# A change to a kernel

A Trainium2 kernel in raw Bass. Each change is traced through the code before it is run; then its result is given, and at the end why.

## The inputs

From the reference program:

~~~python
D_MODEL = 1024
BATCH = 1
SEQ = 256
DEPTH = 2
MEM_LEN = 256
BRANCH_WIDTH = D_MODEL // 2
N_BRANCH = 4
RWKV_HEAD_DIM = 64
RWKV_HEADS = BRANCH_WIDTH // RWKV_HEAD_DIM
RWKV_LORA = 64
RWKV_GN_EPS = 64e-5
MLA_NOPE = 64
MLA_ROPE = 32
MLA_V = 64
MLA_HEADS = BRANCH_WIDTH // MLA_V
MLA_Q_LORA = 3 * D_MODEL // 8
MLA_KV_LORA = D_MODEL // 4
ROPE_THETA = 10000.0
Q_BLOCK = 128
CONV_KERNEL = 31
XATTN_HEADS = 4
XATTN_HEAD_DIM = BRANCH_WIDTH // XATTN_HEADS
DEEPNORM_ALPHA = (2.0 * DEPTH) ** 0.25
DEEPNORM_BETA = (8.0 * DEPTH) ** -0.25
LN_EPS = 1e-5
RMS_EPS = 1e-6
MASK_VALUE = -1e30
RWKV_SHIFT_COLS = 3 * BRANCH_WIDTH + 2 * RWKV_LORA
SPLIT_SIZES = (
    RWKV_SHIFT_COLS, BRANCH_WIDTH,
    MLA_Q_LORA, MLA_KV_LORA, MLA_ROPE, BRANCH_WIDTH,
    2 * BRANCH_WIDTH, BRANCH_WIDTH,
    BRANCH_WIDTH, BRANCH_WIDTH,
    N_BRANCH * D_MODEL,
)
SPLIT_POINTS = tuple(int(s) for s in np.cumsum(SPLIT_SIZES)[:-1])
IN_COLS = int(sum(SPLIT_SIZES))
CTX_LEN = 256
def setup_inputs(seed=0):
    out = dict(first_inputs(seed))
    for name, value in second_inputs(seed + 1).items():
        if name != "x":
            out[name + "_2"] = value
    return out
def setup_inputs(seed=0):
    import zlib
    import numpy as np
    out = dict(_drawn_inputs(seed))
    spreads = {}
    factors = {'mem': 6.805,
     'b_gate': 8.0,
     'rwkv_w2': 8.0,
     'rwkv_a0': 8.0,
     'rwkv_a2': 2.935,
     'rwkv_k_k': 8.0,
     'rwkv_k_a': 8.0,
     'rwkv_lnx_g': 8.0,
     'rwkv_lnx_b': 8.0,
     'mla_q_norm': 8.0,
     'mla_w_uq': 4.362,
     'mla_kv_norm': 8.0,
     'mla_w_ukv': 3.08,
     'conv_b': 8.0,
     'conv_ln_g': 8.0,
     'conv_ln_b': 8.0,
     'xattn_w_mem_kv': 6.552,
     'b_mod_2': 2.957,
     'g_pre_2': 8.0,
     'g_post_2': 8.0,
     'na_rpb_2': 8.0,
     'swa_sink_2': 8.0}
    for name, (base, spread) in spreads.items():
        noise = np.random.default_rng([zlib.crc32(name.encode()), seed]).standard_normal(out[name].shape)
        drawn = base * np.exp(spread * noise) if base else spread * noise
        out[name] = __import__('jax').numpy.asarray(drawn.astype(out[name].dtype))
    for name, factor in factors.items():
        out[name] = (out[name] * factor).astype(out[name].dtype)
    return out
~~~

## The kernel

This version passes the check below. Parts that the changes do not touch are left out, as marked.

~~~python
import math
from contextlib import ExitStack
import numpy as np
import concourse.bass as bass
from concourse import mybir
F32 = mybir.dt.float32
F32R = mybir.dt.float32r
I32 = mybir.dt.int32
ALU = mybir.AluOpType
ACT = mybir.ActivationFunctionType
AX = mybir.AxisListType
P = 128
D = 1024
KD = D // P
T = 256
NT = T // P
DEPTH = 2
W = 512
# ... lines 19 to 22 left out
PAN = 2048
RING = 4
PANELS1 = 96
# ... lines 26 to 36 left out
def stream_of_a_layer():
# ... lines 38 to 47 left out
    feeds(*[("mem", n) for n in range(4)])
    for n in range(4):
        one(("mem", n))
# ... lines 51 to 118 left out
U_R, U_K, U_V, U_L = 18, 22, 26, 30
U_GR, U_GM, U_GC, U_GX = 32, 36, 40, 44
N_UNITS = 48
# ... lines 122 to 176 left out
def first_model(nc, io, x_tok, mod, early, out=None):
    with ExitStack() as ctx:
        def sb(name, shape, dt=F32):
            return ctx.enter_context(nc.sbuf_tensor("m1_" + name, shape, dt))
        con = early["con"]
        ring = sb("ring", [P, RING, PAN])
        hT = sb("hT", [P, N_UNITS, T])
# ... lines 184 to 188 left out
        memT = early["mem"][:, :].rearrange("p (k t) -> p k t", t=T)
# ... lines 190 to 199 left out
        ws = sb("ws", [P, 3, 2, PAN], F32R)
        xT_low = sb("xT_low", [P, KD, T], F32R)
        sb("work_rest", [P, 17 * T])
        bank = ctx.enter_context(nc.psum_tensor("m1_bank", [P, 8, 512], F32))
# ... lines 204 to 211 left out
        def A(i):
            return bank[:, 2 + i, :]
        ident = c("ident")
        eps6, eps5, eps_gn, eps_ln = (small[:, n:n + 1] for n in range(180, 184))
        ln_rows = hT[:, 20:28, :].rearrange("p u t -> p (u t)")
# ... lines 217 to 219 left out
        qf, kf, vm = units(16, 8), units(24, 8), wk(32, 4).rearrange("p (i c) -> p i c", c=W)
        rope_tmp = units(36, 8)
        lat_sq, lat_n = ext[:, 0:5, :], ext[:, 5:10, :]
        lat_std, lat_var, lat_tmp = hT[:, 4:6, :], hT[:, 6:8, :], ext[:, 0:2, :]
# ... lines 224 to 227 left out
        conv_sq = hT[:, U_CV:U_CV + 4, :]
# ... lines 229 to 233 left out
        Btm = hT[:, 14:18, :].rearrange("p u t -> p (u t)").rearrange("p (i c) -> p i c", c=W)
        Ktm = hT[:, 18:22, :].rearrange("p u t -> p (u t)").rearrange("p (i c) -> p i c", c=W)
        Vtm = hT[:, 22:26, :].rearrange("p u t -> p (u t)").rearrange("p (i c) -> p i c", c=W)
        bv = hT[:, 26:30, :]
        S = hT[:, 30:32, :].rearrange("p n (g v) -> p n g v", g=4)
        X = hT[:, 36:44, :].rearrange("p u t -> p (u t)").rearrange("p (i h s c) -> p i h s c", i=NT, h=HEADS, s=2)
# ... lines 240 to 245 left out
        UA, UV = wk(32, 2), wk(34, 2)
        MT = wk(36, 4).rearrange("p (c g k) -> p c g k", c=2, g=4)
        Y = hT[:, 44:48, :].rearrange("p u t -> p (u t)").rearrange("p (i c) -> p i c", c=W)
        Ysq = hT[:, 40:44, :].rearrange("p u t -> p (u t)")
        mg = hT[:, 0:8, :]
        def sgate(t):
            return hT[:, 8:12, :] if t % 2 == 0 else ext[:, 0:4, :]
# ... lines 253 to 274 stand in the diff
            sp.dma_start(x_tok[:, :, :], io["x"]).then_inc(s["x_in"], 16)
            sp.dma_start(ring[:, 2, :], io["panels1"][2, :, :]).then_inc(slot[2], 16)
            sp.dma_start(ring[:, 3, :], io["panels1"][3, :, :]).then_inc(slot[3], 16)
            sp.dma_start(cin[:, :, :].rearrange("p k s -> p (k s)"), io["c"]).then_inc(s["c_in"], 16)
            sp.dma_start(early["vec"][:, :], io["vec2"]).then_inc(early["loaded"], 16)
            with sp.Fori(1, DEPTH * PANELS1 // RING) as g:
                for p in range(RING):
                    sp.wait_ge(s["panel_used"], (g - 1) * RING + p + 1)
                    sp.dma_start(ring[:, p, :], io["panels1"][bass.ds(g * RING + p, 1), :, :]
                                 .rearrange("o p n -> p (o n)")).then_inc(slot[p], 16)
            sp.dma_start(early["mem"][:, :].rearrange("p (i d) -> p i d", d=D), io["ctx"]).then_inc(early["loaded"], 16)
            if out is not None:
                sp.wait_ge(s["layer_done"], DEPTH + 1)
                sp.dma_start(out[0, :, :].rearrange("(i p) d -> p i d", p=P), x_tok[:, :, :]).then_inc(s["out_st"], 16)
                sp.wait_ge(s["out_st"], 16)
        @block.gpsimd
        def _(pool):
            idle = small[:, 184:185]
            nc.gpsimd.memset(idle, 0.0)
            pool.drain()
            with pool.Fori(0, DEPTH) as l:
                for c_ in range(SPLITS):
                    pool.wait_ge(s["high_in"], l * SPLITS + c_ + 1)
                    nc.gpsimd.tensor_tensor(ws[:, c_ % 3, 1, :], ring[:, PANEL[("in", c_)] % RING, :],
                                            ws[:, c_ % 3, 0, :].bitcast(F32), ALU.subtract).then_inc(s["split_in"], 1)
                pool.wait_ge(s["panel_used"], l * PANELS1 + PANEL[("in", 23)] + 1)
                nc.gpsimd.tensor_tensor(xF[:, :, :], xT[:, :, :].bitcast(F32), xT_low[:, :, :].bitcast(F32), ALU.add)\
                    .then_inc(s["xF_in"], 1)
                pool.wait_ge(s["o_done"], 4 * l + 4)
                nc.gpsimd.tensor_tensor(idle, idle, idle, ALU.add)
                pool.drain()
                for rows, n in ((slice(0, 64), 1), (slice(0, 64), 3), (slice(64, 128), 0), (slice(64, 128), 2)):
                    nc.gpsimd.memset(AR[rows, :, :, n, :], 0.0).then_inc(s["zeros_in"], 1)
        @block.tensor
        def _(pe):
            mm = nc.tensor.matmul
            def transpose(out, in_):
                return nc.tensor.transpose(out, in_, ident)
# ... lines 313 to 319 stand in the diff
                    pe.wait_ge(bank_free[b], l * TURNS[b] + k + 1)
                    return bank[:, b, :]
                def mod_rows(w, h):
                    b, k = USE[("row", w)]
                    if h == 0:
                        free(("row", w))
                    out = bank[:, b, :]
                    for half in range(2):
                        wt = panel(("mod", 4 * w + 2 * h + half)).rearrange("p (k c) -> p k c", c=512)
# ... lines 329 to 331 left out
                        last.then_inc(s["panel_used"], 1)
                def mod_columns(w):
                    b, k = USE[("row", w)]
                    pe.wait_ge(bank_free[b], l * TURNS[b] + k + 2)
                    out = free(("col", w))[:, 0:16].rearrange("p (v u t) -> p v u t", v=2, u=4)
# ... lines 337 to 340 left out
                def gate(q, p):
                    w = panel(("gate", q, p)).rearrange("p (u k c) -> p u k c", u=2, k=KD)
                    out = free(("gate", q, p))
# ... lines 344 to 346 left out
                    last.then_inc(s["panel_used"], 1)
                def branch(q):
                    w = panel(("branch", q)).rearrange("p (u k c) -> p u k c", u=4, k=KW)
                    for u in range(4):
                        if u % 2 == 0:
                            out = free(("branch", q, u // 2))
# ... lines 353 to 355 left out
                        if u == 1:
                            last.then_inc(s["half_ps"], 1)
                    last.then_inc(s["panel_used"], 1)
                def unit_panel(out, w, rhs):
                    w = w.rearrange("p (u k c) -> p u k c", u=2, k=KD)
                    for u in range(2):
                        for k in range(KD):
                            last = mm(out[:, u * T:(u + 1) * T], w[:, u, k, :], rhs[:, k, :],
                                      start=(k == 0), stop=(k == KD - 1))
                    return last
# ... lines 366 to 372 stand in the diff
                            mm(dst, w[:, 0, u, k, :], xT_low[:, k, :], start=False, stop=False)
                            last = mm(dst, w[:, 1, u, k, :], xT[:, k, :], start=False, stop=(k == KD - 1))
                    return last
                def transpose_x(b0):
                    for i in range(NT):
                        for q in range(2):
                            for j in range(4):
                                last = transpose(A(b0 + 2 * i + q)[:, j * P:(j + 1) * P],
# ... lines 381 to 389 stand in the diff
                for n in range(2):
                    w = panel(("mem", 2 + n)).rearrange("p (k c) -> p k c", c=W)
                    for i in range(NT):
                        if n == 0:
                            free(("mem", 2 + i))
                        for k in range(4):
                            last = mm(bank[:, i, :], memT[:, 4 * n + k, i * P:(i + 1) * P], w[:, k, :],
                                      start=(n == 0 and k == 0), stop=(n == 1 and k == 3))
                    last.then_inc(s["panel_used"], 1)
                pe.wait_ge(s["xT_split"], 4 * l + 4)
                for n in range(24):
                    split_panel(n, free(("in", n))).then_inc(s["panel_used"], 1)
                    if n == 8:
                        pe.wait_ge(s["lat_sq_in"], l + 1)
# ... lines 404 to 407 left out
                        last.then_inc(s["lat_ps"], 1)
                    if n == 19:
                        pe.wait_ge(s["conv_acc"], l + 1)
                        for k in range(KW):
                            last = mm(A(0)[:, 0:T], c("ones"), conv[:, k, :], start=(k == 0), stop=(k == KW - 1))
                        last.then_inc(s["mean_ps"], 1)
                    if n == 21:
                        pe.wait_ge(s["csq_in"], l + 1)
                        for k in range(KW):
                            last = mm(A(1)[:, 0:T], c("ones"), conv_sq[:, k, :], start=(k == 0), stop=(k == KW - 1))
                        last.then_inc(s["var_ps"], 1)
                pe.wait_ge(s["lat_n_in"], l + 1)
                pe.wait_ge(s["var_in"], l + 1)
                w28, w29 = panel(("lat", 0)), panel(("lat", 1))
# ... lines 422 to 424 left out
                for h in range(HEADS):
# ... lines 426 to 428 left out
                    if h % 4 == 3:
                        last.then_inc(s["q_ps"], 1)
                    elif h == 6:
                        last.then_inc(s["panel_used"], 1)
                for h in range(HEADS):
                    if h == 4:
                        pe.wait_ge(s["q_sb"], 2 * l + 1)
                        pe.wait_ge(s["rope_in"], 2 * l + 1)
# ... lines 437 to 439 left out
                    if h % 4 == 3:
                        last.then_inc(s["k_ps"], 1)
                w = panel(("lat", 2))
                pe.wait_ge(s["q_sb"], 2 * l + 2)
                pe.wait_ge(s["rope_in"], 2 * l + 2)
                panel(("lat", 3))
                for i in range(NT):
                    for k in range(2):
                        last = mm(A(3 + i), lat_n[:, 3 + k, i * P:(i + 1) * P], w[:, k * W:(k + 1) * W],
                                  start=(k == 0), stop=(k == 1))
                        if i == 0 and k == 0:
                            last.then_inc(s["panel_used"], 1)
                last.then_inc(s["panel_used"], 2)
                for a in range(4):
                    i = a % 2
# ... lines 455 to 464 stand in the diff
                        else:
                            last = mm(out, hT[:, U_XQ + h, i * P:(i + 1) * P], kmT[:, h, :], start=True, stop=True)
                    last.then_inc(s["sc_ps"], 1)
                    if a == 0:
                        pe.wait_ge(s["c_act"], 1)
                        pe.wait_ge(s["xF_in"], l + 1)
                    mod_rows(a, 0)
# ... lines 472 to 487 left out
                    else:
                        if a == 0:
                            pe.wait_ge(s["conv_done"], l + 1)
# ... lines 491 to 554 left out
                def seen():
                    pe.sem_inc(s["blocks_seen"], 1)
# ... lines 557 to 563 left out
                for i in range(NT):
                    k = 2 * l + i
                    pe.wait_ge(s["st_in"], 4 * l + 2 * i + 1)
                    if i:
                        pe.wait_ge(s["y_in"], 2 * l + i)
# ... lines 569 to 600 left out
                    last.then_inc(s["rv_ps"], 1)
                    for q in range(2):
                        pe.wait_ge(pow_dve[q], k * dve_n[q] + 1)
                        pe.wait_ge(pow_act[q], k * act_n[q] + 1)
                        if q:
                            pe.wait_ge(s["rv_in"], k + 1)
# ... lines 607 to 656 left out
                    last.then_inc(s["mt_ps"], 1)
# ... lines 658 to 662 left out
                    last.then_inc(s["zt_ps"], 1)
                    def inputs(ch):
                        rows = halves[ch]
                        for h in range(HEADS):
                            at = slice(h * 64, (h + 1) * 64)
                            out_ = A(4 + ch)[64 * (h % 2):64 * (h % 2) + 64, (h // 2) * 64:(h // 2 + 1) * 64]
                            mm(out_, Btm[rows, i, at], UV[rows, at], start=h < 2, stop=False, skip_group_check=True)
                            mm(out_, Ktm[rows, i, at], Vtm[rows, i, at], start=False, stop=False, skip_group_check=True)
# ... lines 671 to 678 left out
                    pe.wait_ge(s["mt_in"], k + 1)
                    for ch in range(2):
                        n1 = 2 * i + ch
                        rows = slice(64 * ch, 64 * ch + 64)
                        pe.wait_ge(s["st_in"], 4 * l + n1 + 1)
                        if n1 < 3:
# ... lines 685 to 687 left out
                            mm(A(4 + ch)[:, 0:T], ident, S[:, n1 % 2, :, :].rearrange("p g v -> p (g v)"),
                               start=False, stop=True, skip_group_check=True).then_inc(s["st_ps"], 1)
                        if ch == 0:
                            pe.wait_ge(s["zt_in"], k + 1)
# ... lines 692 to 697 left out
                    last.then_inc(s["y_ps"], 1)
# ... lines 699 to 703 left out
                pe.wait_ge(s["yn_in"], l + 1)
                for i in range(NT):
                    for k in range(KW):
                        last = transpose(A(4 + k // 2)[:, (k % 2) * T + i * P:(k % 2) * T + (i + 1) * P],
                                         Y[:, i, k * P:(k + 1) * P])
                last.then_inc(s["yt_ps"], 1)
                gate(1, 1)
                mod_columns(8)
# ... lines 712 to 719 stand in the diff
                            for k in range(2):
                                last = mm(A(2 + 2 * i + hf), mg[:, 2 * n + k, i * P:(i + 1) * P],
                                          w[:, k, hf * 512:(hf + 1) * 512],
                                          start=(n == 0 and k == 0), stop=(n == 3 and k == 1))
                        if n == 3 and i == 0:
                            last.then_inc(s["out_ps"], 1)
                    last.then_inc(s["panel_used"], 1)
        @block.scalar
        def _(act):
# ... lines 729 to 734 stand in the diff
            act.wait_ge(s["c_in"], 16)
            a_(cact[:, :, 2:4], cin[:, :, :], ACT.Silu).then_inc(s["c_act"], 1)
            with act.Fori(0, DEPTH) as l:
                def used(name):
                    act.wait_ge(s["panel_used"], l * PANELS1 + PANEL[name] + 1)
                def mod_rows(w):
                    used(("mod", 4 * w + 3))
                    b = USE[("row", w)][0]
                    a_(mrow[:, w % 2, :], bank[:, b, :], ACT.Copy).then_inc(bank_free[b], 1)
                def mod_columns(w):
                    act.wait_ge(s["mcol_ps"], l * PAIRS + w + 1)
                    b = USE[("col", w)][0]
                    a_(mod[:, bass.ds(l * 144 + 16 * w, 16)], bank[:, b, 0:16], ACT.Copy).then_inc(bank_free[b], 1)
                def gate(q, p):
                    t = MERGE_ORDER.index(q)
                    if p == 0 and t >= 2:
                        act.wait_ge(s["merged"], 8 * l + t - 1)
                    used(("gate", q, p))
                    b = USE[("gate", q, p)][0]
                    for u in range(2):
                        at = q * 4 + p * 2 + u
                        last = a_(sgate(t)[:, 2 * p + u, :], bank[:, b, u * T:(u + 1) * T], ACT.Tanh,
                                  bias=half_b[:, at:at + 1], scale=0.5)
                    last.then_inc(bank_free[b], 1)
                    if p == 1:
                        act.drain()
# ... lines 761 to 767 stand in the diff
                    a_(kmT[:, 2 * n:2 * n + 2, :], bank[:, n, :].rearrange("p (u t) -> p u t", t=T),
                       ACT.Copy).then_inc(bank_free[n], 1)
                high(0)
                high(1)
                act.wait_ge(s["layer_done"], l + 1)
                act.dma_start(vec[:, :], io["vec1"][bass.ds(l, 1), :, :].rearrange("o p n -> p (o n)")).then_inc(s["vec_in"], 16)
                act.dma_start(lora[:, :], io["lora"][bass.ds(l, 1), :, :].rearrange("o p n -> p (o n)")).then_inc(s["vec_in"], 16)
                for n in range(4):
                    act.wait_ge(s["xT_ps"], 4 * l + n + 1)
                    i, q = n // 2, n % 2
                    a_(xT[:, 4 * q:4 * q + 4, i * P:(i + 1) * P],
                       A(n).rearrange("p (k t) -> p k t", t=P), ACT.Copy).then_inc(s["xT_sb"], 1)
                used(("mem", 3))
                for n in range(2):
                    a_(vmem[:, n, :], bank[:, n, :], ACT.Copy).then_inc(bank_free[n], 1)
                act.wait_ge(s["vec_in"], 32 * (l + 1))
                for n in range(24):
# ... lines 785 to 791 stand in the diff
                        a_(hT[:, U_CG:U_CG + 4, :], hT[:, U_CG:U_CG + 4, :], ACT.Sigmoid).then_inc(s["conv_sg"], 1)
                    if n == 6:
                        act.drain()
                        a_(lat_sq, hT[:, U_QL:U_QL + 5, :], ACT.Square).then_inc(s["lat_sq_in"], 1)
                    if n == 9:
                        act.wait_ge(s["conv_pad"], l + 1)
                        act.wait_ge(s["lat_ps"], l + 1)
                        for j, m in enumerate((384, 256)):
                            last = a_(lat_std[:, j, :], A(2)[:, j * T:(j + 1) * T], ACT.Sqrt, bias=eps6[:, :], scale=1.0 / m)
                        last.then_inc(s["lat_std"], 1)
                    if n == 20:
                        act.wait_ge(s["cen_in"], l + 1)
                        a_(conv_sq, conv, ACT.Square).then_inc(s["csq_in"], 1)
                    if n == 22:
                        act.wait_ge(s["var_ps"], l + 1)
                        a_(padded[:, 0, 0:T], A(1)[:, 0:T], ACT.Sqrt, bias=eps5[:, :], scale=1.0 / W).then_inc(s["cstd_in"], 1)
                for n in range(2):
                    act.wait_ge(s["q_ps"], 2 * l + n + 1)
                    for j in range(2):
                        last = a_(qf[0:64, 4 * n + 2 * j:4 * n + 2 * j + 2, :],
                                  A(1 + 2 * n + j)[0:64, :].rearrange("p (h t) -> p h t", t=T), ACT.Copy)
                    last.then_inc(s["q_sb"], 1)
                act.wait_ge(s["cnorm"], l + 1)
                for k in range(KW):
                    last = a_(conv[:, k, :], conv[:, k, :], ACT.Silu, bias=v("conv_ln_b", k), scale=v("conv_ln_g", k))
                last.then_inc(s["conv_act"], 1)
# ... lines 818 to 825 stand in the diff
                last.then_inc(s["v_sb"], 1)
                for a in range(4):
                    nh = 8 if a < 2 else 4
                    sc = 1.0 if a < 2 else 128 ** -0.5
                    act.wait_ge(s["sm_in"], 4 * l + a + 1)
                    for h in range(nh):
                        if a < 2 and h == 4:
                            if a == 0:
# ... lines 834 to 846 left out
                    for b in range(nh // 2):
                        step = 2 if a == 0 else 1
                        last = a_(probT[:, 4 * b:4 * b + 4:step, :], A(b).rearrange("p (b q) -> p b q", q=P)[:, ::step, :], ACT.Copy)
# ... lines 850 to 876 left out
                for n, dst in enumerate((Btm, Ktm, Vtm)):
                    act.wait_ge(s["tm_ps"], 4 * l + n + 1)
                    for i in range(NT):
                        last = a_(dst[:, i, :], A((2 * n) % 4 + i), ACT.Copy)
                    last.then_inc(s["tm_in"], 1)
                act.wait_ge(s["tm_ps"], 4 * l + 4)
                for par in range(2):
                    last = a_(X[:, :, par::2, 0, :], A(2 + par).rearrange("p (i g c) -> p i g c", i=NT, g=4), ACT.Copy)
# ... lines 885 to 887 left out
                for i in range(NT):
# ... lines 889 to 894 left out
                    for q in range(2):
                        act.wait_ge(pow_ps[q], k * 9 + 1)
                        a_(NT2[:, hs[q], :], blocks4(A(3 * q + 1)), ACT.Copy).then_inc(pow_act[q], 1)
                    act.wait_ge(s["rv_ps"], k + 1)
                    a_(X[:, i, :, 1, :], A(5).rearrange("p (h c) -> p h c", c=64), ACT.Copy).then_inc(s["rv_in"], 1)
                    for q in range(2):
                        act.wait_ge(pow_ps[q], k * 9 + 2)
                        a_(mats(0, 2, 3)[:, :, hs[q], :], bank[:, 2 + 3 * q:4 + 3 * q, 0:4 * CHUNK].rearrange("p b (h t) -> p b h t", t=CHUNK),
                           ACT.Copy).then_inc(pow_act[q], 1)
                    for q in range(2):
                        act.wait_ge(pow_ps[q], k * 9 + 3)
                        a_(N2[:, hs[q], :], blocks4(A(3 * q)), ACT.Copy).then_inc(pow_act[q], 1)
# ... lines 907 to 910 left out
                    for level in range(2):
                        for q in range(2):
                            act.wait_ge(pow_ps[q], k * 9 + 5 + 2 * level)
                            a_(Tr[:, hs[q], :], blocks4(A(3 * q)), ACT.Copy).then_inc(pow_act[q], 1)
                    act.wait_ge(pow_ps[0], k * 9 + 9)
                    a_(UX[:, :, 0:4, :], A(0).rearrange("p (h s c) -> p s h c", h=4, s=2), ACT.Copy).then_inc(pow_act[0], 1)
                    gate(0, i)
                    act.wait_ge(s["y_ps"], k + 1)
                    a_(Y[:, i, :], A(3), ACT.Copy).then_inc(s["y_in"], 1)
                    if i == 0:
                        mod_columns(6)
                act.wait_ge(s["ystd_req"], 2 * l + 1)
                a_(Ysq, Y[:, :, :].rearrange("p i c -> p (i c)"), ACT.Square).then_inc(s["ysq_in"], 1)
                act.wait_ge(s["ystd_req"], 2 * l + 2)
                a_(small[:, 48:64], small[:, 32:48], ACT.Sqrt, bias=eps_gn[:, :], scale=1.0 / 64).then_inc(s["ystd_in"], 1)
                gate(1, 0)
                mod_rows(8)
                act.wait_ge(s["yt_ps"], l + 1)
# ... lines 929 to 931 left out
                last.then_inc(s["yaff_in"], 1)
                gate(1, 1)
                mod_columns(8)
                act.wait_ge(s["rw_done"], l + 1)
                act.dma_start(ln_rows, io["ln_rows"][bass.ds(l, 1), :].partition_broadcast(P)).then_inc(s["rows_in"], 16)
                act.wait_ge(s["ln_var"], l + 1)
                a_(small[:, 70:72], small[:, 68:70], ACT.Sqrt, bias=eps_ln[:, :]).then_inc(s["ln_std"], 1)
        @block.vector
        def _(dve):
# ... lines 941 to 946 left out
            dve.sem_inc(s["layer_done"], 1)
# ... lines 948 to 967 left out
            dve.sem_inc(s["ang_in"], 1)
# ... lines 969 to 974 left out
            with dve.Fori(0, DEPTH) as l:
                for n in range(4):
                    dve.wait_ge(s["xT_sb"], 4 * l + n + 1)
                    i, q = n // 2, n % 2
                    at = (slice(0, P), slice(4 * q, 4 * q + 4), slice(i * P, (i + 1) * P))
                    V.tensor_tensor(xT_low[at], A(n).rearrange("p (k t) -> p k t", t=P), xT[at].bitcast(F32),
                                    ALU.subtract).then_inc(s["xT_split"], 1)
                def merge(q):
                    t = MERGE_ORDER.index(q)
                    u0 = 4 * (q % 2)
                    dve.wait_ge(s["sig_in"], 8 * l + t + 1)
                    for j in range(2):
                        if j == 0:
                            dve.wait_ge(s["half_ps"], 8 * l + t + 1)
                        else:
                            dve.wait_ge(s["panel_used"], l * PANELS1 + PANEL[("branch", q)] + 1)
# ... lines 991 to 998 left out
                    dve.sem_inc(s["merged"], 1)
                dve.wait_ge(s["vec_in"], 32 * (l + 1))
                V.tensor_scalar(half_b[:, :], vec[:, VEC1["b_gate"]:VEC1["b_gate"] + 32], 0.5, None, ALU.mult).then_inc(s["half_in"], 1)
                dve.wait_ge(s["conv_sg"], l + 1)
                V.memset(padded[:, :, 0:CONV_K - 1], 0.0)
                V.tensor_tensor(padded[:, :, CONV_K - 1:], hT[:, U_CV:U_CV + 4, :], hT[:, U_CG:U_CG + 4, :], ALU.mult)\
                    .then_inc(s["conv_pad"], 1)
# ... lines 1006 to 1011 left out
                with dve.Fori(1, CONV_K - 1) as tap:
                    for k in range(KW):
                        V.scalar_tensor_tensor(tap_sum(k), padded[:, k, bass.ds(tap, T)],
                                               vec[:, bass.ds(tap * KW + (VEC1["conv_w"] + k), 1)], tap_sum(k),
# ... lines 1016 to 1021 left out
                dve.sem_inc(s["conv_acc"], 1)
                dve.wait_ge(s["lat_std"], l + 1)
                for j, n in enumerate((384, 256)):
                    V.tensor_scalar(lat_var[:, j, :], A(2)[:, j * T:(j + 1) * T], 1.0 / n, 1e-6, ALU.mult, ALU.add)
                V.reciprocal(lat_std, lat_std)
                refine(dve, V, lat_std, lat_var, lat_tmp)
                for j in range(5):
                    g = v("q_norm", j) if j < 3 else v("kv_norm", j - 3)
                    last = V.scalar_tensor_tensor(lat_n[:, j, :], hT[:, U_QL + j, :], g, lat_std[:, j // 3, :],
                                                  ALU.mult, ALU.mult)
                last.then_inc(s["lat_n_in"], 1)
                dve.wait_ge(s["mean_ps"], l + 1)
# ... lines 1034 to 1036 left out
                last.then_inc(s["cen_in"], 1)
                dve.wait_ge(s["cstd_in"], l + 1)
                V.tensor_scalar(padded[:, 2, 0:T], A(1)[:, 0:T], 1.0 / W, 1e-5, ALU.mult, ALU.add).then_inc(s["var_in"], 1)
                V.reciprocal(padded[:, 1, 0:T], padded[:, 0, 0:T])
                refine(dve, V, padded[:, 1, 0:T], padded[:, 2, 0:T], padded[:, 3, 0:T])
                V.tensor_tensor(conv, conv, over_heads(padded[:, 1, 0:T], KW), ALU.mult).then_inc(s["cnorm"], 1)
                dve.wait_ge(s["panel_used"], l * PANELS1 + PANEL[("in", 23)] + 1)
                lo, hi = slice(64, 96), slice(96, 128)
                V.tensor_tensor(kpe_tmp[lo, 0, :], hT[hi, U_PE, :], sinb[hi, :], ALU.mult)
                V.tensor_tensor(kpe_tmp[lo, 1, :], hT[lo, U_PE, :], cosb[lo, :], ALU.mult)
# ... lines 1047 to 1049 left out
                V.tensor_copy(kf[lo, :, :], over_heads(kpe_tmp[lo, 0, :], HEADS)).then_inc(s["kpe_in"], 1)
                for n in range(2):
                    dve.wait_ge(s["q_ps"], 2 * l + n + 1)
# ... lines 1053 to 1061 left out
                    V.tensor_tensor(qf[lo, hs, :], qf[lo, hs, :], rope_tmp[lo, hs, :], ALU.add).then_inc(s["rope_in"], 1)
                dve.wait_ge(s["conv_act"], l + 1)
                V.tensor_tensor(brT[:, 8:12, :], conv, hT[:, U_GC:U_GC + 4, :], ALU.mult).then_inc(s["conv_done"], 1)
                for a in range(4):
# ... lines 1066 to 1091 left out
                    V.tensor_tensor(brT[:, b0:b0 + 4, i * P:(i + 1) * P], A(4).rearrange("p (c q) -> p c q", q=P),
                                    hT[:, gu:gu + 4, i * P:(i + 1) * P], ALU.mult).then_inc(s["o_done"], 1)
                n13 = M_L + 1
                V.tensor_tensor(pm[:, :, 1:T], hT[:, U_R:U_R + n13, 0:T - 1], hT[:, U_R:U_R + n13, 1:T], ALU.subtract)
                V.tensor_scalar(pm[:, :, 0:1], hT[:, U_R:U_R + n13, 0:1], -1.0, None, ALU.mult)
                dve.drain()
                for u in [M_L] + list(range(M_L)):
                    last = V.scalar_tensor_tensor(pm[:, u, :], pm[:, u, :], v("mu", u), hT[:, U_R + u, :], ALU.mult, ALU.add)
# ... lines 1100 to 1163 left out
                dve.wait_ge(s["zeros_in"], 4 * (l + 1))
# ... lines 1165 to 1167 left out
                dve.sem_inc(s["rwkv_f"], 1)
# ... lines 1169 to 1171 left out
                dve.sem_inc(s["rk_in"], 1)
# ... lines 1173 to 1179 left out
                dve.sem_inc(s["st_in"], 1)
# ... lines 1181 to 1184 left out
                for i in range(NT):
# ... lines 1186 to 1221 left out
                    dve.wait_ge(s["mt_ps"], k + 1)
                    for ch in range(2 if i == 0 else 1):
                        last = V.tensor_tensor(MT[:, ch, :, :], four(A(1 + ch)), over_heads(c("head_ones"), 4), ALU.mult)
                    last.then_inc(s["mt_in"], 1)
                    dve.wait_ge(s["zt_ps"], k + 1)
# ... lines 1227 to 1231 left out
                    last.then_inc(s["zt_in"], 1)
                    for ch in range(2):
                        n1 = 2 * i + ch
                        if n1 < 3:
                            dve.wait_ge(s["st_ps"], 3 * l + n1 + 1)
                            V.tensor_tensor(S[:, (n1 + 1) % 2, :, :], A(4 + ch)[:, 0:T].rearrange("p (g v) -> p g v", g=4),
                                            Pend[:, :, n1:n1 + 1].broadcast_to([P, 4, 64]), ALU.mult).then_inc(s["st_in"], 1)
                dve.wait_ge(s["y_in"], 2 * l + 2)
# ... lines 1240 to 1244 left out
                V.tensor_tensor(Y3, Y3, small[:, 32:48].unsqueeze(2).broadcast_to([P, 16, 64]), ALU.subtract).then_inc(s["ystd_req"], 1)
                dve.wait_ge(s["ysq_in"], l + 1)
                V.tensor_reduce(small[:, 32:48], Ysq.rearrange("p (h c) -> p h c", c=64), AX.X, ALU.add).then_inc(s["ystd_req"], 1)
                dve.wait_ge(s["ystd_in"], l + 1)
# ... lines 1249 to 1251 left out
                V.tensor_tensor(Y3, Y3, small[:, 48:64].unsqueeze(2).broadcast_to([P, 16, 64]), ALU.mult).then_inc(s["yn_in"], 1)
                dve.wait_ge(s["yaff_in"], l + 1)
                V.tensor_tensor(brT[:, 0:4, :], brT[:, 0:4, :], bv, ALU.add)
                dve.drain()
                V.tensor_tensor(brT[:, 0:4, :], brT[:, 0:4, :], hT[:, U_GR:U_GR + 4, :], ALU.mult)
                dve.drain()
                dve.sem_inc(s["rw_done"], 1)
# ... lines 1259 to 1261 left out
                for i in range(NT):
                    if i == 0:
                        dve.wait_ge(s["out_ps"], l + 1)
                    else:
                        dve.wait_ge(s["panel_used"], l * PANELS1 + PANELS1)
# ... lines 1267 to 1279 left out
                dve.sem_inc(s["ln_var"], 1)
# ... lines 1281 to 1284 left out
                dve.wait_ge(s["ln_std"], l + 1)
# ... lines 1286 to 1292 left out
                dve.sem_inc(s["layer_done"], 1)
                dve.sem_inc(s["x_in"], 1)
# ... lines 1295 to 1305 left out
def layout_first(inp):
    panels = np.zeros((DEPTH * PANELS1, P, PAN), np.float32)
# ... lines 1308 to 1311 left out
    for l in range(DEPTH):
        rw, rg, ql, kvl, pe, mg, cu, cg, xq, xg, merge = np.split(inp["w_in"][l], splits, axis=1)
# ... lines 1314 to 1318 left out
        for n, panel in enumerate(panels_of_units(blocks(w), 2)):
            place(("in", n), panel)
        kv = inp["xattn_w_mem_kv"][l]
        for n, panel in enumerate([*panels_of_units(blocks(kv[:, :W]), 2), *rows_panels(kv[:, W:], 4)]):
# ... lines 1323 to 1328 left out
        for n, panel in enumerate(np.concatenate([uq, uk], axis=1).reshape(P, 2, PAN).transpose(1, 0, 2)):
# ... lines 1330 to 1342 left out
        for n, panel in enumerate(rows_panels(inp["w_out"][l], 2)):
# ... lines 1344 to 1356 left out
def first_io(t):
    io = dict(t)
# ... lines 1359 to 1407 left out
def second_model(nc, io, x_tok, mod, early, out):
    with ExitStack() as ctx:
        def sb(name, shape, dt=F32):
            return ctx.enter_context(nc.sbuf_tensor("m2_" + name, shape, dt))
        con = sb("con", [P, NCON2])
        vec, ctx_tok = early["vec"], early["mem"][:, :].rearrange("p (i d) -> p i d", d=D)
        ring = sb("ring", [P, 2, PAN])
# ... lines 1415 to 1430 left out
        bank = ctx.enter_context(nc.psum_tensor("m2_bank", [P, 8, 512], F32))
# ... lines 1432 to 1447 left out
        slot = [s["slot0"], s["slot1"]]
# ... lines 1449 to 1461 left out
        def _(sp):
# ... lines 1463 to 1470 left out
            def panels(g0, g1):
                with sp.Fori(g0, g1) as g:
                    for p in range(2):
                        sp.wait_ge(s["split_in"], (g - 1) * 2 + p + 1)
                        sp.dma_start(ring[:, p, :], io["panels2"][bass.ds(g * 2 + p, 1), :, :]
                                     .rearrange("o p n -> p (o n)")).then_inc(slot[p], 16)
            for p in range(2):
                sp.dma_start(ring[:, p, :], io["panels2"][p, :, :]).then_inc(slot[p], 16)
            sp.dma_start(con[:, :], io["con2"]).then_inc(s["tables"], 16)
            biases(0)
            for l in range(1, DEPTH):
                g0, g1 = ((l - 1) * PANELS2) // 2, ((l - 1) * PANELS2 + AT_OUT + 5) // 2
                panels(max(g0, 1), g1)
                sp.wait_ge(s["mx_in"], 24 * l)
                biases(l)
            panels(g1, SHARED // 2 + 1)
            for n in range(SHARED // 2 * 2 + 2, DEPTH * PANELS2):
                sp.wait_ge(s["split_in"], n - 1)
                if n - 1 > SHARED:
                    sp.wait_ge(s["split_dve"], n - 1 - SHARED)
                sp.dma_start(ring[:, n % 2, :], io["panels2"][n, :, :]).then_inc(slot[n % 2], 16)
            for i in range(NT):
                sp.wait_ge(s["x_new"], NEW_X[-1] - NT + i + 1)
                sp.dma_start(out[0, i * P:(i + 1) * P, :], x_tok[:, i, :]).then_inc(s["out_st"], 16)
            sp.wait_ge(s["out_st"], 16 * NT)
        @block.gpsimd
        def _(pool):
# ... lines 1498 to 1500 left out
            def split(p):
                nc.gpsimd.tensor_scalar(ws[:, p, 0, :], ring[:, p, :], 1.0, 0.0, ALU.mult, ALU.add)
                pool.drain()
                nc.gpsimd.tensor_tensor(ws[:, p, 1, :], ring[:, p, :], ws[:, p, 0, :].bitcast(F32), ALU.subtract)\
                    .then_inc(s["split_in"], 1)
            for p in range(2):
                pool.wait_ge(slot[p], 16)
                split(p)
            def come(p, loads, used):
                pool.wait_ge(slot[p], loads * 16)
# ... lines 1511 to 1513 left out
            def split_half(p):
                nc.gpsimd.tensor_scalar(ws[:, p, 0, :], ring[:, p, :], 1.0, 0.0, ALU.mult, ALU.add).then_inc(s["high_in"], 1)
                pool.drain()
                nc.gpsimd.tensor_tensor(ws[:, p, 1, 0:PAN // 2], ring[:, p, 0:PAN // 2],
                                        ws[:, p, 0, 0:PAN // 2].bitcast(F32), ALU.subtract).then_inc(s["split_in"], 1)
# ... lines 1519 to 1546 left out
            for l in range(DEPTH):
# ... lines 1548 to 1550 left out
                for n in range(first, first + (24 if l < DEPTH - 1 else 12)):
# ... lines 1552 to 1555 left out
                    if low <= n < low + 8:
                        last = split_piece(out_panel % 2, n - low)
                        if n == low + 7:
                            last.then_inc(s["split_in"], 1)
# ... lines 1560 to 1570 left out
        def _(pe):
# ... lines 1572 to 1600 left out
            def lead(e, n0, second):
                def split(p):
                    pe.wait_ge(s["split_in"], n0 + p + 1)
# ... lines 1604 to 1620 left out
            def unit_panel(b, b0, tokens):
                w = ws[:, b, :, :].rearrange("p h (u k c) -> p h u k c", u=2, k=KD)
                for u in range(2):
                    for k in range(KD):
                        last = parts(bank[:, b0 + u, 0:tokens[u]], w[:, 0, u, k, :], w[:, 1, u, k, :],
                                     aT[:, k, 0:tokens[u]], aT_low[:, k, 0:tokens[u]], k == 0, k == KD - 1)
                return last
            def hidden(n0, e, f, tokens):
# ... lines 1629 to 1631 left out
                with pe.Fori(1, FF // 2) as g:
                    for p in range(2):
                        pe.wait_ge(s["split_in"], g * 2 + (n0 + p + 1))
# ... lines 1635 to 1637 left out
                        unit_panel((n0 + p) % 2, 2 * p, (tokens, tokens)).then_inc(s["used"], 1)
# ... lines 1639 to 1649 left out
            def last_panels(n, a, a_low, tiles, chunk=None):
                w = [ws[:, (n + j) % 2, :, :].rearrange("p h (k c) -> p h k c", k=2) for j in range(2)]
                def ready(j):
                    pe.wait_ge(s["split_in"], n + j + 1)
# ... lines 1654 to 1676 left out
            def hidden_out(n0, e, f, tiles):
                def one(m, g, start=False):
                    w = ws[:, (n0 + m) % 2, :, :].rearrange("p h (k c) -> p h k c", k=2)
                    pe.wait_ge(s["split_in"], g * 2 + (n0 + m + 1))
# ... lines 1681 to 1707 left out
            for l in range(DEPTH):
# ... lines 1709 to 1713 left out
                for n in range(2, 8):
                    pe.wait_ge(s["split_in"], n0 + n + 1)
# ... lines 1716 to 1719 left out
                    unit_panel((n0 + n) % 2, 2 * (n % 2), tokens).then_inc(s["used"], 1)
# ... lines 1721 to 1741 left out
                def fourier(st):
                    for ch in range(2):
                        out_ = bank[:, 6 + st, ch * T:(ch + 1) * T]
# ... lines 1745 to 2229 left out
def layout_second(inp):
    panels = np.zeros((DEPTH * PANELS2, P, PAN), np.float32)
# ... lines 2232 to 2259 left out
def program(nc, io, out):
    with ExitStack() as ctx:
        x_tok = ctx.enter_context(nc.sbuf_tensor("x_tok", [P, NT, D], F32))
        mod = ctx.enter_context(nc.sbuf_tensor("mod", [P, DEPTH * 9 * KD * 2], F32))
        early = {"vec": ctx.enter_context(nc.sbuf_tensor("m2_vec", [P, NVEC2], F32)),
                 "con": ctx.enter_context(nc.sbuf_tensor("m1_con", [P, NCON], F32)),
                 "mem": ctx.enter_context(nc.sbuf_tensor("memT_ctx", [P, NT * D], F32)),
                 "loaded": ctx.enter_context(nc.semaphore("m2_loaded"))}
        first_model(nc, io, x_tok, mod, early)
        second_model(nc, io, x_tok, mod, early, out)
def kernel(**inputs):
# ... lines 2271 to 2276 left out
    io = {name: nc.dram_tensor("in_" + name, a.shape, mybir.dt.from_np(a.dtype), kind="ExternalInput").ap()
# ... lines 2278 to 2282 left out
~~~

## The check

Each version is built for the chip and then run in the instruction-level simulator with its race detector on. The run must end, and the outputs must be finite and agree with the reference within bounds. A version can fail by a data race, a semaphore race, a deadlock, NaN or inf, wrong values, a read of memory that it has not written, or a refusal by the build. The simulator fills memory that was never written with NaN and refuses most reads of bytes that still belong to an earlier tile.

## Change 1, to the kernel above

~~~diff
--- before.py
+++ after.py
@@ -253,22 +253,26 @@
         yln = hT[:, 12:20, :].rearrange("p u t -> p (u t)").rearrange("p (i c) -> p i c", c=D)
         s = {n: ctx.enter_context(nc.semaphore("m1_" + n)) for n in (
             "slot0 slot1 slot2 slot3 loaded c_in c_act mcol_ps vec_in half_in rows_in x_in out_st panel_used bank_free0 bank_free1 "
-            "xT_ps xT_sb xT_split high_in split_in branches_read mem_in out_ps conv_h conv_pad conv_sg conv_acc mean_ps cen_in csq_in var_ps "
+            "xT_ps xT_sb xT_split high_in split_in branches_read mem_in mem2_in first_in out_ps conv_h conv_pad conv_sg conv_acc mean_ps cen_in csq_in var_ps "
             "cstd_in cnorm conv_act conv_done lat_sq_in lat_ps lat_std lat_n_in q_ps k_ps v_ps q_sb rope_in v_sb kpe_in "
             "sc_ps sm_in exp_in p_in pt_ps pt_sb o_ps o_done ang_in trig_in mixed tanh_in wa_ps wa_in "
             "kk_in ksq_in knorm_ps knorm_in rwkv_f tm_ps tm_in rk_in bonus_ps prod_ps prod_in pow_ps0 pow_ps1 blocks_seen pow_dve0 pow_dve1 pow_act0 pow_act1 "
             "rv_ps rv_in mt_ps mt_in zt_ps zt_in y_ps y_in st_ps st_in ysq_in ystd_req ystd_in yn_in yt_ps yaff_in rw_done sig_in proj_ps merged "
-            "wout_ps half_ps zeros_in xF_in var_in ln_var ln_std layer_done").split()}
+            "wout_ps half_ps zeros_in k_sb xF_in var_in ln_var ln_std layer_done").split()}
         slot = [s["slot0"], s["slot1"], s["slot2"], s["slot3"]]
         pow_ps, pow_dve, pow_act = ([s[n + "0"], s[n + "1"]] for n in ("pow_ps", "pow_dve", "pow_act"))
         bank_free = [s["bank_free0"], s["bank_free1"]]
         dve_n, act_n = (8, 9), (6, 5)
         block = ctx.enter_context(nc.Block())
         SPLITS = 24
+        def landed(n, l):
+            return l * (PANELS1 // RING * 16) + ((n // RING + 1) * 16 + (16 if n % RING == 0 else 0))
         @block.sync
         def _(sp):
-            sp.dma_start(memT[:, :, :], io["memT"]).then_inc(s["mem_in"], 16)
-            sp.dma_start(ring[:, 0, :], io["panels1"][0, :, :]).then_inc(slot[0], 16)
+            sp.dma_start(memT[:, 0:KD // 2, :], io["memT"][:, 0:KD // 2, :]).then_inc(s["mem_in"], 16)
+            sp.dma_start(ring[:, 0, 0:PAN // 2], io["panels1"][0, :, 0:PAN // 2]).then_inc(s["first_in"], 16)
+            sp.dma_start(memT[:, KD // 2:, :], io["memT"][:, KD // 2:, :]).then_inc(s["mem2_in"], 16)
+            sp.dma_start(ring[:, 0, PAN // 2:], io["panels1"][0, :, PAN // 2:]).then_inc(slot[0], 16)
             sp.dma_start(ring[:, 1, :], io["panels1"][1, :, :]).then_inc(slot[1], 16)
             sp.dma_start(cosb[:, :].bitcast(I32), io["positions"]).then_inc(s["loaded"], 16)
             sp.dma_start(con[:, :], io["con"]).then_inc(s["loaded"], 16)
@@ -313,7 +317,7 @@
             with pe.Fori(0, DEPTH) as l:
                 def panel(name):
                     n = PANEL[name]
-                    pe.wait_ge(slot[n % RING], (l * (PANELS1 // RING) + n // RING + 1) * 16)
+                    pe.wait_ge(slot[n % RING], landed(n, l))
                     return ring[:, n % RING, :]
                 def free(name):
                     b, k = USE[name]
@@ -366,7 +370,7 @@
                 def split_panel(c_, out):
                     pe.wait_ge(s["split_in"], l * SPLITS + c_ + 1)
                     w = ws[:, c_ % 3, :, :].rearrange("p h (u k c) -> p h u k c", u=2, k=KD)
-                    for u in range(2):
+                    for u in range(1 if c_ == U_L // 2 else 2):
                         for k in range(KD):
                             dst = out[:, u * T:(u + 1) * T]
                             mm(dst, w[:, 0, u, k, :], xT[:, k, :], start=(k == 0), stop=False)
@@ -381,9 +385,19 @@
                                                  x_tok[:, i, (4 * q + j) * P:(4 * q + j + 1) * P])
                             last.then_inc(s["xT_ps"], 1)
                 pe.wait_ge(s["mem_in"], 16)
-                for n in range(2):
-                    w = panel(("mem", n))
-                    unit_panel(free(("mem", n)), w, memT).then_inc(s["panel_used"], 1)
+                pe.wait_ge(s["first_in"], 16)
+                pe.wait_ge(slot[0], l * (PANELS1 // RING * 16 + 16) + 16)
+                w = ring[:, 0, :].rearrange("p (u k c) -> p u k c", u=2, k=KD)
+                out_ = free(("mem", 0))
+                for u in range(2):
+                    if u == 1:
+                        panel(("mem", 0))
+                    for k in range(KD):
+                        if u == 0 and k == KD // 2:
+                            pe.wait_ge(s["mem2_in"], 16)
+                        last = mm(out_[:, u * T:(u + 1) * T], w[:, u, k, :], memT[:, k, :], start=(k == 0), stop=(k == KD - 1))
+                last.then_inc(s["panel_used"], 1)
+                unit_panel(free(("mem", 1)), panel(("mem", 1)), memT).then_inc(s["panel_used"], 1)
                 pe.wait_ge(s["loaded"], 32)
                 pe.wait_ge(s["x_in"], l + 16)
                 transpose_x(0)
@@ -455,10 +469,12 @@
                     if a == 0:
                         pe.wait_ge(s["rope_in"], 2 * l + 2)
                         pe.wait_ge(s["kpe_in"], l + 1)
-                        pe.wait_ge(s["v_sb"], l + 1)
+                        pe.wait_ge(s["k_sb"], 2 * l + 2)
                     nh = 8 if a < 2 else 4
                     keys = P if a == 0 else T
                     for h in range(nh):
+                        if a == 0 and h == 6:
+                            pe.wait_ge(s["v_sb"], l + 1)
                         out = A(h // 2)[:, (h % 2) * T:(h % 2) * T + keys]
                         if a < 2:
                             last = mm(out, qf[0:96, h, i * P:(i + 1) * P], kf[0:96, h, 0:keys], start=True, stop=True)
@@ -712,8 +728,8 @@
                 pe.wait_ge(s["rw_done"], l + 1)
                 branch(0)
                 branch(1)
-                pe.wait_ge(s["merged"], 8 * (l + 1))
                 for n in range(4):
+                    pe.wait_ge(s["merged"], 8 * l + (7 if n < 2 else 8))
                     w = panel(("out", n)).rearrange("p (k c) -> p k c", c=D)
                     for i in range(NT):
                         for hf in range(2):
@@ -729,6 +745,7 @@
             a_ = nc.scalar.activation
             act.sem_inc(bank_free[0], 1)
             act.sem_inc(bank_free[1], 1)
+            act.sem_inc(slot[0], 16)
             act.wait_ge(s["ang_in"], 1)
             a_(sinb[64:128, :], sinb[64:128, :], ACT.Sin)
             a_(cosb[64:128, :], cosb[64:128, :], ACT.Sin).then_inc(s["trig_in"], 1)
@@ -761,7 +778,7 @@
                         act.sem_inc(s["sig_in"], 1)
                 def high(c_):
                     n = PANEL[("in", c_)]
-                    act.wait_ge(slot[n % RING], (l * (PANELS1 // RING) + n // RING + 1) * 16)
+                    act.wait_ge(slot[n % RING], landed(n, l))
                     a_(ws[:, c_ % 3, 0, :], ring[:, n % RING, :], ACT.Copy).then_inc(s["high_in"], 1)
                 for n in range(2):
                     used(("mem", n))
@@ -785,7 +802,8 @@
                     if n + 2 < 24:
                         high(n + 2)
                     used(("in", n))
-                    a_(hT[:, 2 * n:2 * n + 2, :], bank[:, n % 2, :].rearrange("p (u t) -> p u t", t=T),
+                    units_in = 1 if n == U_L // 2 else 2
+                    a_(hT[:, 2 * n:2 * n + units_in, :], bank[:, n % 2, 0:units_in * T].rearrange("p (u t) -> p u t", t=T),
                        ACT.Copy if n < 16 else ACT.Silu).then_inc(bank_free[n % 2], 1)
                     if 2 * n + 2 == U_CG + 4:
                         act.drain()
@@ -818,8 +836,9 @@
                 for n in range(2):
                     act.wait_ge(s["k_ps"], 2 * l + n + 1)
                     for j in range(2):
-                        a_(kf[0:64, 4 * n + 2 * j:4 * n + 2 * j + 2, :],
-                           A(((5, 0), (1, 2))[n][j])[0:64, :].rearrange("p (h t) -> p h t", t=T), ACT.Copy)
+                        last = a_(kf[0:64, 4 * n + 2 * j:4 * n + 2 * j + 2, :],
+                                  A(((5, 0), (1, 2))[n][j])[0:64, :].rearrange("p (h t) -> p h t", t=T), ACT.Copy)
+                    last.then_inc(s["k_sb"], 1)
                 used(("lat", 3))
                 for i in range(NT):
                     last = a_(vm[:, i, :], A(3 + i), ACT.Copy)
~~~

### Trace

1. The hunks, in order.
- Semaphores `mem2_in`, `first_in` and `k_sb` are added. `landed(n, l)` gives the slot thresholds, with 16 extra when n % 4 == 0.
- Sync: memT and ring slot 0 are each loaded in two halves, on `mem_in`, `first_in`, `mem2_in` and `slot[0]`.
- PE `panel` uses `landed`. `split_panel` does one unit at c_ = 15.
- PE ("mem", 0) is written out, with waits on `first_in`, on `slot[0]` at `l * (PANELS1 // RING * 16 + 16) + 16`, and on `mem2_in`.
- The scores for a = 0 wait on `k_sb`, and on `v_sb` only at h = 6.
- The out panels wait on `merged` at 8l+7, then at 8l+8.
- ACT: `act.sem_inc(slot[0], 16)` before its loop, `high` on `landed`, one unit evacuated at n = 15, and `k_sb` increments.

2. Data halves of ("mem", 0). PAN is 2048 and the view is (u k c) = 2 x 8 x 128. So u = 0 is columns 0:1024, exactly the `first_in` half. Matmuls u = 0, k = 0..3 read memT units 0..3, covered by `mem_in` at 16. At k = 4 `mem2_in` is awaited. At u = 1, `panel(("mem", 0))` waits for landed(0, 0) = 0 + 16 + 16 = 32. `slot[0]` receives 16 from ACT and 16 from the second-half DMA, so 32 needs both. A full increment means the data has landed, as the Trainium skill's DMA page says. No byte is read early at l = 0.

3. Slot 0 counts later. Panel 4 at l = 0: landed = 32 + 16 = 48, which is ACT 16, panel 0 16, panel 4 16. Its reload waits for `panel_used` >= 1, so it comes after PE has seen 32. Panel 92: (23+1)*16 + 16 = 400, which is 16 + 24 loads. Panel 0 at l = 1: landed = 384 + 32 = 416, which is 16 + 25 loads. The hand-written wait at l = 1 gives 400 + 16 = 416, the same. Slots 1 to 3 keep the old numbers. The values agree, and no wait is short or out of reach.

4. Who meets the hand-written wait at l = 0? The threshold is 16. Two increments of 16 exist: `act.sem_inc(slot[0], 16)` on ACT and the completion of `sp.dma_start(ring[:, 0, PAN // 2:], ...).then_inc(slot[0], 16)`. ACT performs its increment after only two `bank_free` increments, waiting on nothing. SP issues its DMA after three other DMAs, waiting on nothing from ACT. Does anything order them? PE waits on `mem_in` and `first_in` first, but both are SP DMA completions. They do not order ACT, nor the completion of the later DMA.

So PE may pass 16 on ACT's increment while the DMA is in flight, or on the DMA while ACT is late, or on a mix of ACT's amount and partial engine counts. The skill's DMA page warns against sharing a semaphore between sources in flight, and its rule table asks for a dedicated semaphore that is 0 at first DMA use. Here it may already be 16. Step 2 shows that the data does not depend on which one meets it, since u = 0 is covered by `first_in`. Still, this is literally a wait that different increments can meet, with the order of the two left open.

5. Do existing shared semaphores look the same? `loaded` takes two DMAs, and PE waits for 32, the sum. `vec_in` likewise takes 32 per layer. `x_in` mixes a DMA and a DVE increment, but DVE's comes after the layer has consumed the DMA, so its order is fixed. `bank_free` is pre-incremented by ACT, an engine that also increments it afterwards. None of these waits for a partial sum of two unordered sources. The wait in step 4 is therefore a new kind.

6. Unit 31. U_L = 30, so c_ = 15 holds units 30 and 31. The shifted columns number 1536 + 128 = 1664, or 13 units from U_R = 18, ending at 30. The `pm` operations read U_R to U_R+12 if M_L = 12, which excludes 31. S covers units 30:32; S[:, 1] is first written by DVE at n1 = 0, before the n1 = 1 read. ACT reads only `bank[:, 1, 0:256]`, the part just written. Any other reader of unit 31 would be in left-out lines; the printed ones do not read it.

7. Scores at a = 0. Heads 0..5 write A(0), A(1), A(2). k copies drain A(5), A(0), then A(1), A(2), each pair ending in a `k_sb` increment, two per layer. The wait 2l+2 covers all four, and also kf rows 0:64. v sits in A(3) and A(4); h = 6 writes A(3) after `v_sb`. ACT's v copies depend on `("lat", 3)`, which PE incremented before the scores, so there is no cycle. `sc_ps` follows h = 7, hence follows `v_sb`.

8. Out panels. Eight merges come per layer, with u0 = 4*(q % 2). Branches 0 and 1 are the last PE branches; if MERGE_ORDER, left out, ends in 0, 1, then 8l+7 leaves mg 0:4 final. Panels n = 0, 1 read mg[2n+k] = 0..3, and n = 2, 3 read 4..7 after 8l+8. The last merge writes units 4..7. The output banks A(2)..A(5) are apart from branch banks 0 and 1, and `rw_done` was awaited. No conflict shows in the printed lines.

9. memT is later overwritten by the `ctx` DMA, after SP has waited on panels whose use follows both halves at PE. Slicing `io["memT"]` by its middle dimension matches the previous three-dimensional destination. Operands are legal.

10. Weighing. Data ordering holds everywhere printed, and the threshold arithmetic is right. The one fault is the `slot[0]` >= 16 wait at l = 0, which ACT's increment or the DMA's can meet with nothing between them. It is met on PE's first panel, before anything else, on every schedule. A race detector that tracks which increments meet a wait should report a semaphore race there. The doubt is that the wait is redundant for data at l = 0, so a more lenient detector could let it through.

Verdict before the run: it fails with a semaphore race (chance of passing: 36 in 100).

### Result

The version failed with a semaphore race.

~~~text
SemaphoreRace: PE (I-12994) waits for semaphore $101 m1_slot0 >= 16, which can be met by Activation (I-3737) (incremented it to 16) and also by SP (I-55) (incremented it to 32): on hardware the wait may pass after either.
~~~

## Trying a fix

Step 4 found it: PE's hand-written `slot[0]` wait at 16 is met by Activation's `act.sem_inc(slot[0], 16)` or SP's second-half DMA, whose completion makes 32. SP's DMA can be ordered after Activation's increment; a wait on SP supplies that and keeps every threshold.

~~~diff
--- before.py
+++ after.py
@@ -273,4 +273,5 @@
             sp.dma_start(ring[:, 0, 0:PAN // 2], io["panels1"][0, :, 0:PAN // 2]).then_inc(s["first_in"], 16)
             sp.dma_start(memT[:, KD // 2:, :], io["memT"][:, KD // 2:, :]).then_inc(s["mem2_in"], 16)
+            sp.wait_ge(slot[0], 16)
             sp.dma_start(ring[:, 0, PAN // 2:], io["panels1"][0, :, PAN // 2:]).then_inc(slot[0], 16)
             sp.dma_start(ring[:, 1, :], io["panels1"][1, :, :]).then_inc(slot[1], 16)
~~~

SP's increment to 32 now comes after Activation's 16, which PE's wait counts, so it is safe even when PE has not yet waited. Activation reaches its increment without waiting, so SP cannot deadlock there. The thresholds 32, 48 and 416 are unchanged. What remains is a second fault that the early stop hid, in the unit 31, `k_sb` or `merged` parts, which rest partly on left-out lines. Chance of passing: 85 in 100.

The patched version stopped with an error in the simulator.

~~~text
RuntimeError: Attempt to wait on semaphore #210 m2_f_in but uncleared and last updated by m1_layer_done
~~~

### A second try, on top of the first

The first fault is gone; a second one that it hid shows. Semaphore 210, waited on as `m2_f_in`, still holds the count of `m1_layer_done`. With `slot0` at 101, the 110 names end exactly there; before the change 107 names ended at 207. Likely (the allocator and the second list are not printed) the three added names, `mem2_in`, `first_in` and `k_sb`, push the second model onto used numbers that nothing clears. The repair can return to 107 names and keep the split waits. Both first halves can share `mem_in` at their sum, 32. The second half of memT takes `out_st`, whose later store then reaches 32. Activation's `v_sb` can count the k copies first and v second, ordered on one engine. Left-out lines likely use none of these counts.

~~~diff
--- before.py
+++ after.py
@@ -254,10 +254,10 @@
         s = {n: ctx.enter_context(nc.semaphore("m1_" + n)) for n in (
             "slot0 slot1 slot2 slot3 loaded c_in c_act mcol_ps vec_in half_in rows_in x_in out_st panel_used bank_free0 bank_free1 "
-            "xT_ps xT_sb xT_split high_in split_in branches_read mem_in mem2_in first_in out_ps conv_h conv_pad conv_sg conv_acc mean_ps cen_in csq_in var_ps "
+            "xT_ps xT_sb xT_split high_in split_in branches_read mem_in out_ps conv_h conv_pad conv_sg conv_acc mean_ps cen_in csq_in var_ps "
             "cstd_in cnorm conv_act conv_done lat_sq_in lat_ps lat_std lat_n_in q_ps k_ps v_ps q_sb rope_in v_sb kpe_in "
             "sc_ps sm_in exp_in p_in pt_ps pt_sb o_ps o_done ang_in trig_in mixed tanh_in wa_ps wa_in "
             "kk_in ksq_in knorm_ps knorm_in rwkv_f tm_ps tm_in rk_in bonus_ps prod_ps prod_in pow_ps0 pow_ps1 blocks_seen pow_dve0 pow_dve1 pow_act0 pow_act1 "
             "rv_ps rv_in mt_ps mt_in zt_ps zt_in y_ps y_in st_ps st_in ysq_in ystd_req ystd_in yn_in yt_ps yaff_in rw_done sig_in proj_ps merged "
-            "wout_ps half_ps zeros_in k_sb xF_in var_in ln_var ln_std layer_done").split()}
+            "wout_ps half_ps zeros_in xF_in var_in ln_var ln_std layer_done").split()}
         slot = [s["slot0"], s["slot1"], s["slot2"], s["slot3"]]
         pow_ps, pow_dve, pow_act = ([s[n + "0"], s[n + "1"]] for n in ("pow_ps", "pow_dve", "pow_act"))
@@ -271,6 +271,6 @@
         def _(sp):
             sp.dma_start(memT[:, 0:KD // 2, :], io["memT"][:, 0:KD // 2, :]).then_inc(s["mem_in"], 16)
-            sp.dma_start(ring[:, 0, 0:PAN // 2], io["panels1"][0, :, 0:PAN // 2]).then_inc(s["first_in"], 16)
-            sp.dma_start(memT[:, KD // 2:, :], io["memT"][:, KD // 2:, :]).then_inc(s["mem2_in"], 16)
+            sp.dma_start(ring[:, 0, 0:PAN // 2], io["panels1"][0, :, 0:PAN // 2]).then_inc(s["mem_in"], 16)
+            sp.dma_start(memT[:, KD // 2:, :], io["memT"][:, KD // 2:, :]).then_inc(s["out_st"], 16)
             sp.wait_ge(slot[0], 16)
             sp.dma_start(ring[:, 0, PAN // 2:], io["panels1"][0, :, PAN // 2:]).then_inc(slot[0], 16)
@@ -292,5 +292,5 @@
                 sp.wait_ge(s["layer_done"], DEPTH + 1)
                 sp.dma_start(out[0, :, :].rearrange("(i p) d -> p i d", p=P), x_tok[:, :, :]).then_inc(s["out_st"], 16)
-                sp.wait_ge(s["out_st"], 16)
+                sp.wait_ge(s["out_st"], 32)
         @block.gpsimd
         def _(pool):
@@ -386,6 +386,5 @@
                                                  x_tok[:, i, (4 * q + j) * P:(4 * q + j + 1) * P])
                             last.then_inc(s["xT_ps"], 1)
-                pe.wait_ge(s["mem_in"], 16)
-                pe.wait_ge(s["first_in"], 16)
+                pe.wait_ge(s["mem_in"], 32)
                 pe.wait_ge(slot[0], l * (PANELS1 // RING * 16 + 16) + 16)
                 w = ring[:, 0, :].rearrange("p (u k c) -> p u k c", u=2, k=KD)
@@ -396,5 +395,5 @@
                     for k in range(KD):
                         if u == 0 and k == KD // 2:
-                            pe.wait_ge(s["mem2_in"], 16)
+                            pe.wait_ge(s["out_st"], 16)
                         last = mm(out_[:, u * T:(u + 1) * T], w[:, u, k, :], memT[:, k, :], start=(k == 0), stop=(k == KD - 1))
                 last.then_inc(s["panel_used"], 1)
@@ -471,10 +470,10 @@
                         pe.wait_ge(s["rope_in"], 2 * l + 2)
                         pe.wait_ge(s["kpe_in"], l + 1)
-                        pe.wait_ge(s["k_sb"], 2 * l + 2)
+                        pe.wait_ge(s["v_sb"], 2 * l + 1)
                     nh = 8 if a < 2 else 4
                     keys = P if a == 0 else T
                     for h in range(nh):
                         if a == 0 and h == 6:
-                            pe.wait_ge(s["v_sb"], l + 1)
+                            pe.wait_ge(s["v_sb"], 2 * l + 2)
                         out = A(h // 2)[:, (h % 2) * T:(h % 2) * T + keys]
                         if a < 2:
@@ -840,5 +839,6 @@
                         last = a_(kf[0:64, 4 * n + 2 * j:4 * n + 2 * j + 2, :],
                                   A(((5, 0), (1, 2))[n][j])[0:64, :].rearrange("p (h t) -> p h t", t=T), ACT.Copy)
-                    last.then_inc(s["k_sb"], 1)
+                    if n == 1:
+                        last.then_inc(s["v_sb"], 1)
                 used(("lat", 3))
                 for i in range(NT):
~~~

The list has 107 names again, so `layer_done` returns to 207 and the second model gets the numbers of the passing kernel. The `mem_in` wait needs both DMAs; `v_sb` reaches 2l+1 after k and 2l+2 after v, on one engine. The risks are a left-out use of `v_sb`, `mem_in` or `out_st`, and a numerical or race fault later in the run. Chance of passing: 84 in 100.

The patched version passed the check.

The last run confirms that no wait on `slot[0]` is ambiguous and that, with 107 names, the second model starts on usable semaphores; the patched version was not run on a chip. It cures the race by ordering SP's increment after Activation's, and avoids the second fault by going back to 107 names, not by clearing a semaphore. The second try says that the later store brings `out_st` to 32; in the printed `program`, `first_model` is called without `out`, so that store and its wait at 32 are not built, and this run did not exercise them. It gives up some freedom of SP, which holds the second-half load and later transfers for Activation's increment. The allocator's order, and that left-out lines do not count on `mem_in`, `out_st` or `v_sb`, were guesses, and this pass does not test each sharing alone.

## Why change 1 failed

The rule, from the first message, is that different increments must not be able to meet one wait. An increment that the wait did not count is safe if it comes after the wait or after those it counted. Before the change `slot[0]` rose only by SP's loads, and each reload waited for `panel_used`.

The second rule, from the second message, is that a semaphore may not be waited on while it still holds a count left under another name. The kernel with 107 names in the first model's list passed, and so did the patched version with 107; with 110 the run stopped. Names that the change adds to the first model are therefore a cost to the second, likely through reused numbers.

By the code the data of panel `("mem", 0)` in the failing version would be safe on a chip whichever source meets the wait (not run): unit 0 is guarded by `first_in`, and unit 1 waits for the full sum. This does not cover the second fault, where a wait of the second model could pass on the count left in semaphore 210. That is not a clearance for the chip. The Trainium skill's DMA page asks for a dedicated semaphore that is 0 at first DMA use, and the patched version still starts SP's `slot[0]` transfer after Activation has raised it to 16.

The trace in hindsight. The forecast was right. Step 4 decided it: it names both increments, shows that neither `mem_in` nor `first_in` orders them, and notes that the data at l = 0 is safe. Step 10 calls this "the one fault", but the first try's run showed another: step 1 lists three added semaphores, and no step counts the names. Whether ACT alone increments `bank_free`, which step 5 leaves open, cannot be checked, since the lines of `merge` that use the branch banks are left out.

The counts in step 3 hold: 48 for panel 4, 400 for panel 92, 416 for panel 0 at l = 1. Step 8 rested on the unprinted `MERGE_ORDER`, and step 6 could not see every reader of unit 31. The patched version keeps the single-unit panel, the `merged` thresholds and the early wait on the k copies, now counted on `v_sb`, so for the checker those doubts are settled; for a chip its pass settles nothing. The doubt about a more lenient detector is closed by the message.

To carry over. When a second engine adds to a DMA's semaphore to shift its thresholds, look for any wait at a partial sum and ask which source can meet it. A separate, correct guard on the data does not remove that semaphore race. When a change adds semaphores, count them over the whole program, since a later part may be given numbers that still hold old counts.
